# A change to a kernel

A Trainium2 kernel in raw Bass. Each change is traced through the code before it is run; then its result is given, and at the end why.

## The inputs

From the reference program:

~~~python
D_MODEL = 2048
BATCH = 1
SEQ = 256
DEPTH = 1
ATTN_HEAD_DIM = 64
D_ATTN = D_MODEL // 2
N_ATTN_HEADS = D_ATTN // ATTN_HEAD_DIM
ROT_DIM = ATTN_HEAD_DIM // 4
ROPE_THETA = 500000.0
DILATED_PATTERNS = ((128, 1), (512, 4), (2048, 16))
ATTN_BLOCK = 128
SSM_HEAD_DIM = 64
D_SSM = D_MODEL // 2
N_SSM_HEADS = D_SSM // SSM_HEAD_DIM
SSM_GROUPS = 4
SSM_STATE = 128
CONV_WIDTH = 4
SSD_CHUNK = 128
D_CONV = D_SSM + 2 * SSM_GROUPS * SSM_STATE
DT_MIN = 1e-3
DT_MAX = 1e-1
D_MIX = D_ATTN + D_SSM
D_IN = 3 * D_ATTN + D_SSM + D_CONV + N_SSM_HEADS
N_MEM = 256
N_CROSS_HEADS = 4
CROSS_HEAD_DIM = 128
D_CROSS = N_CROSS_HEADS * CROSS_HEAD_DIM
D_FF = 4 * D_MODEL
EPS = 1e-6
PLE_DIM = 256
RMS_EPS = 1e-6
N_HEADS = 16
QK_NOPE_DIM = 128
QK_ROPE_DIM = 64
V_HEAD_DIM = 128
QK_HEAD_DIM = QK_NOPE_DIM + QK_ROPE_DIM
Q_LORA_RANK = 768
KV_LORA_RANK = 512
ROPE_THETA_2 = 10000.0
Q_BLOCK = 128
D_RNN = D_MODEL
RNN_BLOCKS = 16
RNN_BLOCK_DIM = D_RNN // RNN_BLOCKS
LRU_C = 8.0
def setup_inputs(seed=0):
    out = dict(first_inputs(seed))
    for name, value in second_inputs(seed + 1).items():
        if name != "x":
            out[name + "_2"] = value
    return out
def setup_inputs(seed=0):
    import zlib
    import numpy as np
    out = dict(_drawn_inputs(seed))
    spreads = {}
    factors = {'g_q': 4.307,
     'g_k': 3.848,
     'g_attn_out': 3.756,
     'conv_b': 3.072,
     'g_ssm_out': 4.007,
     'g_cross': 8.0,
     'g_mem': 8.0,
     'g_cq': 8.0,
     'g_ck': 8.0,
     'g_mlp': 2.855,
     'b_gate_2': 62.296,
     'q_norm_2': 8.0,
     'kv_norm_2': 5.996,
     'conv_b_2': 41.584,
     'b_rg_a_2': 200.0,
     'b_rg_x_2': 64.0,
     'ple_norm_2': 200.0,
     'w_rg_a_2': 64.0,
     'w_rg_x_2': 7.306,
     'lru_lambda_2': 60.336,
     'ffn_norm_2': 8.0,
     'w_peer_q_2': 4.476,
     'peer_subkeys_2': 4.473,
     'peer_u_2': 4.93,
     'peer_v_2': 4.438,
     'p_2': 6.385,
     'w_ple_gate_2': 8.0,
     'w_ple_proj_2': 6.396}
    for name, (base, spread) in spreads.items():
        noise = np.random.default_rng([zlib.crc32(name.encode()), seed]).standard_normal(out[name].shape)
        drawn = base * np.exp(spread * noise) if base else spread * noise
        out[name] = jnp.asarray(drawn.astype(out[name].dtype))
    for name, factor in factors.items():
        out[name] = (out[name] * factor).astype(out[name].dtype)
    return out
~~~

## The kernel

This version passes the check below. Parts that the changes do not touch are left out, as marked.

~~~python
from contextlib import ExitStack
import numpy as np
import concourse.bass as bass
from concourse import mybir
F32 = mybir.dt.float32
U32 = mybir.dt.uint32
I32 = mybir.dt.int32
R32 = mybir.dt.float32r
ALU = mybir.AluOpType
ACT = mybir.ActivationFunctionType
AXX = mybir.AxisListType.X
NEG = -1e30
EPS = 1e-6
T = 256
# ... lines 15 to 41 left out
class Layer:
# ... lines 43 to 50 left out
    def done(self, c):
        b, j = divmod(c, self.per)
        return self.after(self.unit0 + (b + 1) * self.parts - 1, j)
    def end(self):
        return self.done0 + self.units * self.per
def stream():
    out, u, c, d = {}, 0, 0, 0
    for row in LAYERS:
        a = out[row[0]] = Layer(row, u, c, d)
        u, c, d = u + a.units, c + a.n, a.end()
    return out, u
def counted(items):
    at, out = 0, {}
    for name, n in items:
        out[name] = at
# ... lines 66 to 72 stand in the diff
SQ = counted([("g_mix", 4), ("mem", 4), ("attn", 2), ("ssm", 4), ("g_cross", 16),
              ("g_mlp", 16), ("attn_norm", 16), ("q_norm", 2), ("kv_norm", 1), ("ffn_norm", 16), ("ple_norm", 8),
              ("final", 16)])
HSQ = counted([("rope", 4), ("ck", 1), ("cq", 1)])
NORM = counted([("g_mix", 1), ("mem", 1), ("attn", 1), ("ssm", 4), ("g_cross", 1), ("g_mlp", 1), ("attn_norm", 1),
                ("q_norm", 1), ("kv_norm", 1), ("ffn_norm", 1), ("ple_norm", 1), ("final", 1)])
HEAD, EXP = {"attn": 0, "cross": 16, "mla": 20}, {"attn": 0, "mla": 16}
RXN = {"g_mix": 1, "g_cross": 3, "g_mlp": 4, "attn_norm": 5, "ffn_norm": 6, "ple_norm": 7}
NORMED = counted([(n, 16) for n in ("g_mix", "g_cross", "g_mlp", "attn_norm", "ffn_norm", "ple_norm")])
class Engine:
    def __init__(self, e, own=None):
        self.e, self.own, self.n, self.met, self.last = e, own, 0, {}, None
    def wait_ge(self, sem, n):
        if n > self.met.get(id(sem), 0):
            self.met[id(sem)] = n
            self.e.wait_ge(sem, n)
# ... lines 89 to 91 left out
    def done(self, ins, sig=None):
        if sig is None:
            self.n += 1
            sig = (self.own, self.n)
        ins.then_inc(sig[0], 1)
        self.last = sig
def step(g):
    if g is not None:
        next(g, None)
def drain(g):
    for _ in g:
# ... lines 103 to 113 left out
    for _ in g:
        step(g)
        yield
def build(nc, A, out):
    ctx = ExitStack()
    with ctx:
        def sb(name, shape, dt=F32):
            return ctx.enter_context(nc.sbuf_tensor(name, shape, dt))
        def sem(name):
            return ctx.enter_context(nc.semaphore(name))
        co, ncon = offsets(CONSTS)
        vo, nvec = offsets(VECS)
        L, NUNITS = stream()
        STREAM = [A[n][i] for n, a in L.items() for i in range(a.units)]
        X = sb("X", [128, 16, T])
        with nc.sbuf_tensor("HF", [128, 2, 16 * T], F32) as HF:
            pass
        HS = sb("HS", [128, 2, 16 * T], R32)
        with nc.sbuf_tensor("BIG", [128, 20480], F32) as BIG:
# ... lines 133 to 139 left out
        TMP = sb("TMP", [128, 2, 1024])
        RS = sb("RS", [128, 2, T])
        SM = sb("SM", [128, 512])
        GT = sb("GT", [128, T])
        KEEP = sb("KEEP", [128, 4, T])
        GA = sb("GA", [128, 2, 128])
        RX, CX = KEEP[:, 2, :], KEEP[:, 3, :]
        PS = [ctx.enter_context(nc.psum_tensor(f"ps{i}", [128, 512], F32)) for i in range(8)]
# ... lines 148 to 150 left out
        def score_bank(k):
            return PS[4 + k % 2][:, :]
        def con(name):
            o, n = co[name]
            return CON[:, o:o + n]
        def vec(name, i=0, n=1):
            o = vo[name][0] + i
            return VEC[:, o:o + n]
# ... lines 159 to 170 left out
        mix, hg = [bigr(4096, 16), bigr(8192, 16)], [hs[0], bigr(4096, 16)]
# ... lines 172 to 202 left out
        QP = HF[:, 0, 0:2048].rearrange("p (c t) -> p c t", t=T)
        K2 = HF[:, :, :].rearrange("p a b -> p (a b)")[:, 2048:6144].rearrange("p (c t) -> p c t", t=T)
        V2 = [HF[:, 1, 2048:4096], big(4096, 2048)]
        MP, MPT = [big(6144, 512), big(6656, 512), big(7168, 512)], TMP[:, 0, 0:384]
        HN = big(0, 4096).rearrange("p (i d) -> p i d", i=2)
        SC = big(4096, 4096).rearrange("p (i c n) -> p i c n", i=2, c=16)
# ... lines 209 to 214 stand in the diff
        EX = CS1[:, 0, :].bitcast(U32).rearrange("p (i k) -> p i k", i=2)
        DOT = CS1[:, 1, :].rearrange("p (i k) -> p i k", i=2)
        OUT = chunks(0, 16)
# ... lines 218 to 235 stand in the diff
        s_rg, s_trig, s_mask = sem("w_rg_in"), sem("trig2_in"), sem("mask2_in")
        s_sk, s_p = sem("subkeys_in"), sem("p_in")
        s_row = [sem(f"rows{i}_in") for i in range(5)]
        s_store = [sem(f"out{i}_stored") for i in range(4)]
        s_hi, s_lo, s_mm = sem("unit_high"), sem("unit_low"), sem("products_done")
        s_bank = [sem(f"bank{i}_evacuated") for i in range(3)]
        s_score, s_sfree = sem("score_filled"), [sem(f"score{i}_free") for i in range(2)]
        s_turn, s_tfree = sem("turn_filled"), sem("turn_free")
        s_out, s_ofree = sem("out_filled"), sem("out_free")
        s_square, s_sq, s_nfree = sem("squares_ready"), sem("squares_summed"), sem("norm_free")
        s_nhi, s_nlo, s_rx = sem("normed_high"), sem("normed_low"), sem("rstd_ready")
# ... lines 247 to 259 left out
                                                       sem("rg_exp"), sem("rg_arg"), sem("rg_sqrt"), sem("rg_scanned"))
        s_gelu, s_ym, s_gin, s_gate = sem("y_gelu"), sem("y_gated"), sem("gate_in"), sem("gate_sigmoid")
        s_yhi, s_ys = sem("y_high"), sem("y_cut")
        s_low, s_lowhi, s_lowcut = sem("low_scaled"), sem("low_high"), sem("low_cut")
# ... lines 264 to 270 stand in the diff
        s_ang, s_lin, s_lexp, s_alog = sem("angles_ready"), sem("log1p_in"), sem("log1p_exp"), sem("a_log_exp")
        s_halfhi, s_hsquare, s_hsum = sem("rms_high"), sem("head_squares"), sem("head_squares_summed")
        def rms_groups(nch):
            at, c = [], 0
            while c < nch:
                m = min(1 if c == 0 else 3 if c == 1 else 4, nch - c)
                at.append((c, m))
# ... lines 278 to 282 left out
        def sig_score(k):
            return s_sfree[k % 2], k // 2 + 1
# ... lines 285 to 291 left out
        def sync(e):
            for u in range(NUNITS):
# ... lines 294 to 296 left out
                if u == L["w2_low"].unit0 + 6:
# ... lines 298 to 301 left out
                    e.wait_ge(s_ofree, OUTS["attn"] + 16)
                    e.dma_start(con("mask"), A["mask2"]).then_inc(s_mask, 16)
# ... lines 304 to 312 left out
            for i in range(4):
                e.wait_ge(s_store[i], 16)
        @block.gpsimd
# ... lines 316 to 327 stand in the diff
                                     in_offset=bass.IndirectOffsetOnAxis(ap=EX[:, i, 16 * h + k:16 * h + k + 1], axis=0)
                                     ).then_inc(s_row[slot], 16)
        @block.tensor
        def tensor(e):
            pe = Engine(e)
            xbc, cut, xr, scanned, pq = [0], [False], [0], [0], [0]
            def mm(o, l, r, start, stop):
                return e.matmul(o, l, r, start=start, stop=stop, skip_group_check=True)
            def tr(o, i):
                k = i.shape[0]
                return e.transpose(o, i, con("ident")[0:k, 0:k])
            def bank_done(L, c):
                pe.wait_ge(*sig_bank(L, c))
            def score_free(k):
                if k >= 2:
                    pe.wait_ge(s_sfree[k % 2], k // 2)
# ... lines 344 to 373 left out
            def normed(name):
                def src(k):
                    pe.wait_ge(s_nlo, NORMED[name] + k + 1)
# ... lines 377 to 383 left out
            def ones(n, q, sq, m, first, last):
                if first:
                    pe.wait_ge(s_nfree, n)
                pe.wait_ge(s_square, q + 1)
                for k in range(m):
                    p = mm(norm_bank[:, 0:T], con("ones"), sq[:, k, :], first and k == 0, last and k == m - 1)
                p.then_inc(s_sq, 1)
            def norm_sum(name, j, m=1):
                ones(NORM[name], SQ[name] + j, sq_slot(j * m, m), m, j == 0, (j + 1) * m == 16)
# ... lines 393 to 397 left out
            def norm_end(name):
                for c in range(13, 16):
                    norm_sum(name, c)
            def columns(row, n, t):
                pe.wait_ge(s_rx, n)
                pe.wait_ge(s_tfree, t)
# ... lines 404 to 411 left out
            def head_rstd(nch, per, k, q):
                rows = nch * per
                sel, w = (con("sel2"), 30) if per == 2 else (con("sel1"), 3)
                score_free(k)
                for c in range(nch):
# ... lines 417 to 420 left out
                    if c % 4 == 3:
                        p.then_inc(s_score if c == nch - 1 else s_hsum, 1)
            def norm_rope():
                head_rstd(16, 2, SCORE["rope_rms"], HSQ["rope"])
                yield
                for c in range(16):
# ... lines 427 to 432 left out
                    p.then_inc(s_score, 1)
# ... lines 434 to 436 left out
                    else:
                        pe.wait_ge(*sig_score(k))
                    score_free(k + 1)
                    mm(score_bank(k + 1)[:, 0:T], con("rot1"), QK[:, c, :], True, True).then_inc(s_score, 1)
# ... lines 441 to 449 left out
            def before():
                yield from norm_rope()
                yield from mem_sums()
            def softmax_head(name, h, score, P, PT, causal, vl, lo, rows, ahead=2):
                k = SCORE[name] + h
                score_free(k)
                score(score_bank(k)).then_inc(s_score, 1)
# ... lines 457 to 460 left out
                pe.wait_ge(s_tfree, t)
# ... lines 462 to 465 left out
                pe.wait_ge(s_tfree, t + 1)
                pe.wait_ge(s_ofree, OUTS[name] + h)
# ... lines 468 to 475 left out
            def attn(h):
                c, lo = h // 2, 64 * (h % 2)
                def score(b):
# ... lines 479 to 487 left out
            def ssd_pre():
                for _ in range(4):
                    yield
                for s, src in enumerate((ACS, DT)):
                    pe.wait_ge(s_acs, 1)
                    pe.wait_ge(s_tfree, TURN["acs"] + s)
# ... lines 494 to 497 left out
            def turned(src, t):
                pe.wait_ge(s_tfree, t)
# ... lines 500 to 517 left out
            def ssd_head(h):
# ... lines 519 to 521 left out
                if h % 4 == 0:
# ... lines 523 to 527 left out
                    p.then_inc(s_score, 1)
                k += 1
                score_free(k)
                mm(score_bank(k)[:, 0:T], con("ident")[0:16, h:h + 1].to_broadcast([16, 128]), ACS, True,
                   True).then_inc(s_score, 1)
# ... lines 533 to 535 left out
                pe.wait_ge(s_tfree, t)
                mm(tr_bank[:, 0:64], BT[:, g * 128:g * 128 + 128], XW, True, True).then_inc(s_turn, 1)
                yield
                ob = out_bank[lo:lo + 64, 0:T]
                pe.wait_ge(s_tfree, t + 1)
                pe.wait_ge(s_ofree, OUTS["ssd"] + h)
                mm(ob[:, 0:128], XST[:, 0, h * 64:h * 64 + 64], WW[h % 2][:, 0:128], True, True)
                mm(ob[:, 128:T], XST[:, 1, h * 64:h * 64 + 64], WW[h % 2][:, 128:T], True, False)
                mm(ob[:, 128:T], PV, ECS[h % 3], False, True).then_inc(s_out, 1)
                yield
            def head_norm(name):
# ... lines 547 to 549 left out
                for c in range(4):
                    pe.wait_ge(s_rb, n)
                    score_free(k + 1 + c)
                    mm(score_bank(k + 1 + c)[:, 0:T], con("ident")[0:4, c:c + 1].to_broadcast([4, 128]), SM[0:4, 0:T], True,
                       True).then_inc(s_score, 1)
# ... lines 555 to 611 left out
            def cross(h):
                def score(b):
                    pe.wait_ge(*sig_score(SCORE["cq"] + 4))
# ... lines 615 to 629 left out
            def rglru():
                for c0 in range(0, 16, 4):
# ... lines 632 to 634 left out
                    for c in range(c0, c0 + 4):
# ... lines 636 to 640 left out
                        mm(score_bank(k)[:, T:2 * T], WRG[:, 2048 + c * 128:2048 + c * 128 + 128], XR[:, c, :], True,
                           True).then_inc(s_score, 1)
# ... lines 643 to 658 left out
            def rope2(k, buf):
                score_free(k)
                mm(score_bank(k)[:, 0:T], con("rot2"), buf, True, True).then_inc(s_score, 1)
# ... lines 662 to 677 left out
            def mla(h):
                lo = 64 * (h % 2)
                def score(b):
# ... lines 681 to 690 left out
            drain(pipeline(mla(h) for h in range(16)))
# ... lines 692 to 694 left out
            def rows():
                for _ in range(4):
                    yield
                pe.wait_ge(s_hk, 1)
# ... lines 699 to 704 left out
            def scoring():
                for h in range(8):
# ... lines 707 to 717 left out
                    p.then_inc(s_score, 1)
                    yield
            g_row, g_sc = rows(), scoring()
            def beside():
                while True:
                    step(g_row)
                    step(g_row)
                    step(g_sc)
                    yield
            def evac_pq(c):
                pq[0] = c + 1
# ... lines 729 to 747 stand in the diff
                if c:
                    gated(c - 1)
            dense(L["w2_pg"], cut_by(hg, s_nlo, lambda k: NORMED["ple_norm"] + k + 1), evac_pg)
            gated(15)
        @block.scalar
        def scalar(e):
            s = Engine(e, s_a)
            xbc, cut, xr, scanned, pq = [0], [False], [0], [0], [0]
            def act(o, i, f, sig=None, bias=0.0, scale=1.0, acc=None):
                s.prev()
                if acc is not None:
                    s.done(e.activation(o, i, f, bias=bias, scale=scale, accum_out=acc), sig)
                else:
                    s.done(e.activation(o, i, f, bias=bias, scale=scale), sig)
# ... lines 762 to 764 left out
            def bank_done(L, c):
                s.wait_ge(*sig_bank(L, c))
# ... lines 767 to 782 left out
            def normed_high(name, gain, c, m=1, fresh=None):
                n = NORMED[name]
                for j in range(c, c + m):
                    act(hn_of(name)[0][:, j, :], X[:, j, :], ACT.Identity, (s_nhi, n + j + 1), scale=vec(gain, j))
                if c >= 8:
                    s.wait_ge(s_sq, SQ[name] + (c - 8) // m + 1)
                act(sq_slot(c, m), X[:, c:c + m, :], ACT.Square, (s_square, SQ[name] + c // m + 1))
            def rstd(name, n, groups, dst, div):
                s.wait_ge(s_sq, groups)
# ... lines 792 to 798 stand in the diff
                    normed_high(name, name, c)
                return evac
            def angles():
                e.dma_start(MEM, A["memT"]).then_inc(s_mem, 16)
                for _ in range(6):
# ... lines 804 to 808 left out
            def head_rstd(src, nch, k, q, n, dst, rows):
# ... lines 810 to 813 left out
                s.wait_ge(s_score, k + 1)
# ... lines 815 to 823 left out
            def mem_sums():
                s.wait_ge(s_mem, 16)
                s.wait_ge(s_qkr, 16)
                for j in range(4):
                    if j >= 2:
                        s.wait_ge(s_sq, SQ["mem"] + j - 1)
# ... lines 830 to 835 left out
            def before():
                yield from norm_rope()
                yield from mem_sums()
            def softmax_head(name, h, P, PT, scale, masked, causal, o, lo, rows, ahead=2):
                k, n = SCORE[name] + h, HEAD[name] + h
                s.wait_ge(s_max, n + 1)
                for i in range(2):
                    d = den(h)
                    if masked:
                        act(P[:, i * T:i * T + T], P[:, i * T:i * T + T], ACT.Exp, (s_exp, EXP[name] + h + 1) if i else None,
                            bias=d[:, i:i + 1], acc=d[:, 2 + i:3 + i])
                    else:
                        if h >= 3:
                            s.wait_ge(s_turn, TURN[name] + h - 2)
                        act(P[:, i * T:i * T + T], score_bank(k)[:, i * T:i * T + T], ACT.Exp, sig_score(k) if i else None,
                            bias=d[:, i:i + 1], scale=scale, acc=d[:, 2 + i:3 + i])
# ... lines 852 to 855 left out
                if h:
                    s.wait_ge(s_out, OUTS[name] + h)
                copy(PT[:, 0:w], tr_bank[:, 0:w], (s_tfree, t + 1))
                yield
                s.wait_ge(s_out, OUTS[name] + h + 1)
# ... lines 861 to 887 left out
            def ssd_head(h):
                k, t = SCORE["ssd"] + h + h // 4 + 1, TURN["ssd0"] + h + 2 * (h // 8)
                s.wait_ge(s_seg, h + 1)
                if h >= 3:
                    s.wait_ge(s_out, OUTS["ssd"] + h - 2)
# ... lines 893 to 897 left out
                if h:
                    s.wait_ge(s_out, OUTS["ssd"] + h)
# ... lines 900 to 940 left out
            for i in range(4):
                e.dma_start(X[:, 4 * i:4 * i + 4, :], A["xT"][:, 4 * i:4 * i + 4, :]).then_inc(s_x[i], 16)
# ... lines 943 to 957 left out
            def evac_v(c):
                block, i = divmod(c, 2)
                s.wait_ge(s_mm, L["w_v"].done(c))
                s.wait_ge(s_tfree, TURN["rx"] + 1)
                act(VT[:, i, 256 * block:256 * block + 256], bank(L["w_v"], c)[:, 0:256], ACT.Identity, sig_bank(L["w_v"], c),
                    scale=SM[:, 289 + i:290 + i])
# ... lines 964 to 985 left out
            def evac_cv(c):
                block, i = divmod(c, 2)
                s.wait_ge(s_mm, L["w_cv"].done(c))
                s.wait_ge(s_tfree, TURN["mem"] + 1)
# ... lines 990 to 1026 left out
            def rglru():
                for c0 in range(0, 16, 4):
# ... lines 1029 to 1034 left out
                    for j in range(4):
                        k = SCORE["rglru"] + c0 + j
                        s.wait_ge(s_score, k + 1)
# ... lines 1038 to 1082 left out
            def evac_uq(c):
                s.wait_ge(s_mm, L["w2_uq"].done(c))
                copy(QN[:, c, :] if c < 16 else QP[:, c - 16, :], bank(L["w2_uq"], c)[:, 0:T], sig_bank(L["w2_uq"], c))
            dense(L["w2_uq"], evac_uq)
            def evac_k2(c):
                s.wait_ge(s_mm, L["w2_uk"].done(c))
                copy(K2[:, c, :], bank(L["w2_uk"], c)[:, 0:T], sig_bank(L["w2_uk"], c))
            dense(L["w2_uk"], evac_k2)
            def evac_v2(c):
                block, i = divmod(c, 2)
                s.wait_ge(s_mm, L["w2_uv"].done(c))
# ... lines 1094 to 1096 left out
            def mla(h):
                yield from softmax_head("mla", h, MP[h % 3], MPT, 192.0 ** -0.5, True, True, QN[:, h, :], 0, 128)
            drain(pipeline(mla(h) for h in range(16)))
# ... lines 1100 to 1110 left out
            def rows():
# ... lines 1112 to 1120 left out
            def scoring():
                for h in range(8):
# ... lines 1123 to 1125 left out
                    s.wait_ge(s_score, k + 1)
# ... lines 1127 to 1136 left out
            def evac_pq(c):
                pq[0] = c + 1
            dense(L["w_pq"], evac_pq, beside())
            drain(g_sc)
            s.wait_ge(s_mm, L["w_pq"].end())
            s.wait_ge(s_p, 16)
            copy(pin[0], PTF, (s_phi, 1))
            def evac_pr(c):
# ... lines 1145 to 1160 stand in the diff
                s.wait_ge(s_res, c + 1)
                if c >= 2:
                    s.wait_ge(s_sq, SQ["final"] + c - 1)
                act(tmp(c % 2)[:, 0, :], X[:, c, :], ACT.Square, (s_square, SQ["final"] + c + 1))
            dense(L["w2_pg"], evac_pg)
            rstd("final", 0, SQ["final"] + 16, RS[:, 0, :], 2048)
        @block.vector
        def vector(e):
            v = Engine(e, s_v)
            xbc, cut, xr, scanned, pq, rowed, late = [0], [False], [0], [0], [0], [False], [False]
            found = [0]
# ... lines 1172 to 1177 left out
            def tt(o, a, b, op, sig=None):
                v.prev()
                v.done(e.tensor_tensor(o, a, b, op), sig)
            def stt(o, a, s, b, op0, op1, sig=None):
                v.prev()
                v.done(e.scalar_tensor_tensor(out=o, in0=a, scalar=s, in1=b, op0=op0, op1=op1), sig)
# ... lines 1184 to 1186 left out
            def recip(o, i, sig=None):
                v.prev()
                v.done(e.reciprocal(o, i), sig)
# ... lines 1190 to 1195 left out
            def bank_done(L, c):
                v.wait_ge(*sig_bank(L, c))
# ... lines 1198 to 1212 left out
            def scaled(o, L, c, sig=None, rows=128):
                v.wait_ge(s_mm, L.done(c))
                tt(o, bank(L, c)[0:rows, 0:T], RX[0:rows, :], ALU.mult, sig or sig_bank(L, c))
            def normed_low(name, c):
                n = NORMED[name] + c + 1
                hi, lo = hn_of(name)
                v.wait_ge(s_nhi, n)
                stt(lo[:, c, :], X[:, c, :], vec(name, c), hi[:, c, :].bitcast(F32), ALU.mult, ALU.subtract, (s_nlo, n))
            def norm_end(name):
                normed_low(name, 15)
                v.wait_ge(s_nfree, NORM[name] + 1)
                recip(RX, RX, (s_rx, RXN[name]))
            def add_x(L, c):
                v.wait_ge(s_mm, L.done(c))
# ... lines 1227 to 1256 left out
            def head_rstd(k, dst, n):
                v.wait_ge(*sig_score(k))
                recip(dst, dst, (s_rb, n))
            def norm_rope():
                head_rstd(SCORE["rope_rms"], SM[0:32, 0:T], 1)
                yield
                for c in range(16):
                    k = SCORE["rope"] + 2 * c
                    v.wait_ge(s_score, k + 1)
# ... lines 1266 to 1271 left out
                    v.wait_ge(s_score, k + 2)
# ... lines 1273 to 1277 left out
            def mem_sums():
                for _ in range(4):
                    yield
                v.wait_ge(s_nfree, NORM["mem"] + 1)
# ... lines 1282 to 1286 left out
            def before():
                yield from norm_rope()
                yield from mem_sums()
            def softmax_head(name, h, P, ring, scale, mask, causal, ahead=2):
                k, n, t, d = SCORE[name] + h, HEAD[name] + h, TURN[name] + h, den(h)
                v.wait_ge(s_score, k + 1)
# ... lines 1293 to 1303 left out
                else:
                    v.wait_ge(*sig_score(k))
# ... lines 1306 to 1344 left out
            def ssd_b():
# ... lines 1346 to 1348 left out
                v.wait_ge(s_turn, TURN["bt"] + 1)
# ... lines 1350 to 1360 left out
            def ssd_head(h):
                g, c, lo = h // 4, h // 2, 64 * (h % 2)
                k, E_, W, ecs = SCORE["ssd"] + h + g, EE[h % 2], WW[h % 2], ECS[h % 3]
                if h % 4 == 0:
                    v.wait_ge(s_score, k + 1)
# ... lines 1366 to 1368 left out
                v.wait_ge(s_score, k + 1)
# ... lines 1370 to 1374 left out
                if h:
                    v.wait_ge(s_turn, TURN["ssd0"] + h + 2 * ((h - 1) // 8))
                ts(XW, XST[:, 0, h * 64:h * 64 + 64], E_[:, 127:128], DTT[:, 0, h:h + 1], ALU.mult, ALU.mult)
                if h >= 2:
                    v.wait_ge(s_out, OUTS["ssd"] + h - 1)
# ... lines 1380 to 1386 left out
                v.wait_ge(s_out, OUTS["ssd"] + h + 1)
# ... lines 1388 to 1393 left out
            def head_norm(name, src, g, n):
# ... lines 1395 to 1397 left out
                for c in range(4):
                    v.wait_ge(s_score, k + 2 + c)
# ... lines 1400 to 1402 left out
            def rms_steps(name, n, src, sums, r, gain, half, halves, hi, lo, sem, j0):
                for _ in range(sums):
                    yield
                v.wait_ge(s_nfree, NORM[name] + n + 1)
# ... lines 1407 to 1472 left out
            def evac_ck(c):
                v.wait_ge(s_mm, L["w_ck"].done(c))
                tt(CK[:, c, :], bank(L["w_ck"], c)[:, 0:T], KEEP[:, 0, :], ALU.mult, sig_bank(L["w_ck"], c))
            v.wait_ge(s_ofree, 16)
# ... lines 1477 to 1493 left out
            for half in range(2):
                up, down = L[f"w_up{half}"], L[f"w_down{half}"]
                def evac_up(c):
                    n, buf = 32 * half + c + 1, tmp(c % 2)
                    v.wait_ge(s_mm, up.done(c))
# ... lines 1499 to 1508 left out
            def rglru():
                for c0 in range(0, 16, 4):
# ... lines 1511 to 1514 left out
                    for j in range(4):
                        yield
                        v.wait_ge(*sig_score(SCORE["rglru"] + c0 + j))
# ... lines 1518 to 1551 left out
            def rope2(k, buf, sig):
                rt = TMP[:, 1, 0:T]
                v.wait_ge(s_score, k + 1)
# ... lines 1555 to 1562 left out
            def evac_yo(c):
                v.wait_ge(s_mm, L["w2_rnn_o"].done(c))
# ... lines 1565 to 1576 left out
            def mla(h):
                yield from softmax_head("mla", h, MP[h % 3], 3, 192.0 ** -0.5, con("mask"), True)
            drain(pipeline(mla(h) for h in range(16)))
# ... lines 1580 to 1583 left out
            def evac_ao(c):
                v.wait_ge(s_mm, L["w2_ao"].done(c))
# ... lines 1586 to 1593 left out
            def rows():
# ... lines 1595 to 1602 left out
            def top16(vals, v16, i16):
# ... lines 1604 to 1606 left out
                v.done(e.max_index(i16[:, 0:8], v16[:, 0:8], vals))
                yield
                v.prev()
                v.done(e.match_replace(vals, v16[:, 0:8], vals, -3e38))
                v.prev()
                v.done(e.max(v16[:, 8:16], vals))
                v.prev()
# ... lines 1614 to 1620 stand in the diff
                BV, BI = RT[:, 96:112], RT[:, 112:128].bitcast(U32)
# ... lines 1622 to 1627 stand in the diff
                copy(TOPF, TOPI)
                tt(CAND.rearrange("p (a b) -> p a b", a=16), TOPV[:, 0, :].unsqueeze(2).to_broadcast([128, 16, 16]),
                   TOPV[:, 1, :].unsqueeze(1).to_broadcast([128, 16, 16]), ALU.add)
                yield
# ... lines 1632 to 1641 left out
                total(I12, EQ, ALU.add)
                yield
                stt(I12[:, 0:16], I12[:, 0:16], 128.0, I12[:, 16:32], ALU.mult, ALU.add)
                ts(GA[:, i, 16 * h:16 * h + 16], BV, BV[:, 0:1], None, ALU.subtract)
                copy(EX[:, i, 16 * h:16 * h + 16], I12[:, 0:16], (s_ext, n + 1))
                found[0] = n + 1
            def arrived(q):
# ... lines 1649 to 1702 stand in the diff
                    step(g_row)
                    step(g_row)
                    step(g_ex)
                    yield
            def evac_pq(c):
                if c >= 8:
                    v.wait_ge(s_score, SCORE["score"] + c // 2 - 3)
                scaled(PQ[:, c % 8, :], L["w_pq"], c)
                pq[0] = c + 1
            dense(L["w_pq"], evac_pq, beside())
            late[0] = True
            v.wait_ge(s_phi, 1)
# ... lines 1715 to 1728 stand in the diff
                tt(PRJ[:, c, :], PRJ[:, c, :], GT[:, :], ALU.mult)
                tt(X[:, c, :], X[:, c, :], PRJ[:, c, :], ALU.add, (s_res, c + 1))
            dense(L["w2_pg"], evac_pg)
            v.wait_ge(s_nfree, NORM["final"] + 1)
            recip(RS[:, 0, :], RS[:, 0, :])
            for c in range(16):
                stt(OUT[:, c, :], X[:, c, :], vec("final_norm", c), RS[:, 0, :], ALU.mult, ALU.mult,
# ... lines 1736 to 1774 left out
def kernel(**inp):
# ... lines 1776 to 1833 left out
    vec = {
# ... lines 1835 to 1856 left out
~~~

## The check

Each version is built for the chip and then run in the instruction-level simulator with its race detector on. The run must end, and the outputs must be finite and agree with the reference within bounds. A version can fail by a data race, a semaphore race, a deadlock, NaN or inf, wrong values, a read of memory that it has not written, or a refusal by the build. The simulator fills memory that was never written with NaN and refuses most reads of bytes that still belong to an earlier tile.

## Change 1, to the kernel above

~~~diff
--- before.py
+++ after.py
@@ -66,7 +66,7 @@
         at += n
     return out
 SCORE = counted([("rope_rms", 1), ("rope", 32), ("attn", 16), ("ssd", 20), ("ck", 5), ("cq", 5), ("cross", 4),
-                 ("rglru", 16), ("kr", 1), ("qp", 8), ("mla", 16), ("score", 8), ("acc", 8)])
+                 ("rglru", 16), ("kr", 1), ("qp", 8), ("mla", 16), ("score", 8)])
 TURN = counted([("rx", 1), ("mem", 1), ("acs", 2), ("attn", 16), ("bt", 1), ("xst0", 2), ("ssd0", 8), ("xst4", 2),
                 ("ssd8", 8), ("cross", 4), ("mla", 16), ("rows", 8)])
 OUTS = counted([("attn", 16), ("ssd", 16), ("cross", 4), ("mla", 16)])
@@ -209,6 +209,8 @@
         ACC = HF[:, 1, :].rearrange("p (i d) -> p i d", i=2)
         PQ, SK, HK = chunks(8192, 8), big(10240, 2048), chunks(14336, 16)
         ROWS = [big(12288 + 2048 * i, 2048) for i in range(4)] + [HF[:, 0, 0:2048]]
+        DIAG = [HF[:, 0, 3584 + 128 * i:3712 + 128 * i] for i in range(4)]
+        SQT = [TMP[:, 1, 512 * j:512 * j + 512].rearrange("p (c t) -> p c t", c=4) for j in range(2)]
         PTF = HF[:, 0, 3072:3584].rearrange("p (c t) -> p c t", t=T)
         PRJ = chunks(8192, 16)
         RT = TMP[:, 0, :]
@@ -218,18 +220,27 @@
         def den(h):
             return SM[:, 256 + 8 * (h % 4):264 + 8 * (h % 4)]
         def gates(n):
-            h, i = divmod(n, 2)
-            o = 384 + 2 * (8 * i + h)
+            i, h = divmod(n, 8)
+            o = 384 + 2 * n
             return GA[:, i, 16 * h:16 * h + 16], DOT[:, i, 16 * h:16 * h + 16], SM[:, o:o + 2]
-        gathers = [("u", 0, k) for k in range(16)]
-        for n in range(1, 16):
-            gathers += [("u", n, k) for k in range(16)] + [("v", n - 1, k) for k in range(16)]
-        gathers += [("v", 15, k) for k in range(16)]
-        taken, place, used = {g: q for q, g in enumerate(gathers)}, [], [[] for _ in ROWS]
-        for q in range(len(gathers)):
-            s = q % 4 if q < 32 else (q + 2) % 5
-            place.append((s, len(used[s]) + 1, used[s][-1] if used[s] else None))
-            used[s].append(q)
+        us, vs = [[(x, n, k) for n in range(16) for k in range(16)] for x in ("u", "v")]
+        gathers = []
+        for a in range(256):
+            gathers.append(us[a])
+            while vs and a >= 16 * vs[0][1] + 17 and (256 - len(vs)) * 224 < (a - 31) * 240:
+                gathers.append(vs.pop(0))
+        gathers += vs
+        taken = {g: q for q, g in enumerate(gathers)}
+        def by_vector(g):
+            return g[0] == "u" or g[2] % 4 == 3
+        place, used, turn, seen = [], [[] for _ in ROWS], [], [0, 0]
+        for q, g in enumerate(gathers):
+            b = q % 4 if q < 32 else (q + 2) % 5
+            place.append((b, len(used[b]) + 1, used[b][-1] if used[b] else None))
+            used[b].append(q)
+            seen[by_vector(g)] += 1
+            turn.append(seen[by_vector(g)])
+        HALF0 = taken["v", 7, 15]
         s_con, s_vec, s_pos, s_mem = sem("con_in"), sem("vec_in"), sem("positions_in"), sem("mem_in")
         s_x = [sem(f"x{i}_in") for i in range(4)]
         s_w = [sem(f"raw{i}_in") for i in range(NRAW)]
@@ -264,7 +275,9 @@
         s_kr, s_qp = sem("kr_roped"), sem("qp_roped")
         s_ohi, s_os, s_mixin, s_mixhi, s_mix = (sem("o_high"), sem("o_cut"), sem("mix_in"), sem("mix_high"),
                                                 sem("mix_cut"))
-        s_hk, s_ext, s_used = sem("hk_ready"), sem("experts_found"), sem("rows_used")
+        s_hk, s_ext = sem("hk_ready"), sem("experts_found")
+        s_vused, s_pused, s_diag, s_gates = sem("rows_used_by_vector"), sem("rows_used_by_tensor"), sem("diagonal"), sem("gates")
+        s_acc, s_tb, s_tbf = sem("values_joined"), sem("values_turned"), sem("values_added")
         s_gexp, s_gact = sem("gates_exp"), sem("acts_gelu")
         s_phi, s_pin, s_sig, s_res = sem("p_high"), sem("p_cut"), sem("ple_sigmoid"), sem("ple_added")
         s_pout = sem("out_ready")
@@ -316,12 +329,12 @@
         def gpsimd(e):
             e.wait_ge(s_turn, TURN["rows"] + 8)
             for q, (table, n, k) in enumerate(gathers):
-                h, i = divmod(n, 2)
+                i, h = divmod(n, 8)
                 slot, count, before = place[q]
                 if table == "u" and k == 0:
                     e.wait_ge(s_ext, n + 1)
                 if before is not None:
-                    e.wait_ge(s_used, before + 1)
+                    e.wait_ge(s_vused if by_vector(gathers[before]) else s_pused, turn[before])
                 elif slot == 4:
                     e.wait_ge(s_mm, L["w_pq"].end())
                 e.indirect_dma_start(out=ROWS[slot], out_offset=None, in_=A["peer_" + table],
@@ -729,19 +742,56 @@
             dense(L["w_pq"], normed("ffn_norm"), evac_pq, beside())
             drain(g_sc)
             dense(L["w2_pp"], cut_by(pin, s_pin, lambda k: 1))
-            for j in range(8):
-                k = SCORE["acc"] + j
-                score_free(k)
-                for c in (2 * j, 2 * j + 1):
-                    for i in range(2):
-                        pe.wait_ge(s_used, taken["v", 14 + i, 15] + 1)
-                        p = tr(score_bank(k)[:, c % 2 * T + i * 128:c % 2 * T + i * 128 + 128],
-                               ACC[:, i, c * 128:c * 128 + 128])
-                p.then_inc(s_score, 1)
-                if j >= 3:
-                    norm_sum("ple_norm", j - 3, 2)
-            for j in range(5, 8):
-                norm_sum("ple_norm", j, 2)
+            def value(q, n, k):
+                i, slot, p = n // 8, place[q][0], turn[q]
+                if (n, k) == (0, 0):
+                    pe.wait_ge(s_sfree[0], SCORE["score"] // 2 + 4)
+                    pe.wait_ge(s_sfree[1], SCORE["score"] // 2 + 4)
+                    pe.wait_ge(s_tfree, TURN["rows"] + 8)
+                    pe.wait_ge(s_ofree, OUTS["mla"] + 16)
+                if (n, k) == (8, 0):
+                    for c in (13, 14, 15):
+                        bank_done(L["w2_pp"], c)
+                    pe.wait_ge(s_nfree, NORM["ple_norm"])
+                pe.wait_ge(s_diag, p)
+                pe.wait_ge(s_row[slot], 16 * place[q][1])
+                for b in range(4):
+                    m = mm(PS[4 - 4 * i + b][:, :], DIAG[(p - 1) % 4], ROWS[slot][:, 512 * b:512 * b + 512], n % 8 + k == 0,
+                           n % 8 == 7 and k == 14)
+                m.then_inc(s_pused, 1)
+            def turned_values(i, j):
+                pe.wait_ge(s_acc, 4 * i + 4 if i == 0 else 5 + j)
+                if j >= 2:
+                    pe.wait_ge(s_tbf, 4 * i + j - 1)
+                for c in range(4):
+                    p = tr(PS[4 + j % 2][:, 128 * c:128 * c + 128], ACC[:, i, 512 * j + 128 * c:512 * j + 128 * c + 128])
+                p.then_inc(s_tb, 1)
+            def half_sum(i, j):
+                q = SQ["ple_norm"] + 4 * i + j
+                pe.wait_ge(s_square, q + 1)
+                for c in range(4):
+                    p = mm(PS[7][:, 128 * i:128 * i + 128], con("ones"), SQT[j % 2][:, c, :], j + c == 0, j == 3 and c == 3)
+                p.then_inc(s_sq, 1)
+            for q, (table, n, k) in enumerate(gathers):
+                if not by_vector(gathers[q]):
+                    value(q, n, k)
+                if q == HALF0 + 8:
+                    turned_values(0, 0)
+                    turned_values(0, 1)
+                if q == HALF0 + 16:
+                    turned_values(0, 2)
+                    turned_values(0, 3)
+                    half_sum(0, 0)
+                    half_sum(0, 1)
+                if q == HALF0 + 24:
+                    half_sum(0, 2)
+                    half_sum(0, 3)
+            for j in range(4):
+                turned_values(1, j)
+                if j >= 2:
+                    half_sum(1, j - 2)
+            half_sum(1, 2)
+            half_sum(1, 3)
             def gated(c):
                 ones(NORM["final"], SQ["final"] + c, tmp(c % 2), 1, c == 0, c == 15)
             def evac_pg(c):
@@ -792,7 +842,7 @@
                 act(dst, norm_bank[:, 0:T], ACT.Sqrt, (s_nfree, NORM[name] + n + 1), bias=con("eps"), scale=1.0 / div)
             def norm_end(name):
                 s.wait_ge(s_nlo, NORMED[name] + 16)
-                rstd(name, 0, SQ[name] + (4 if name == "g_mix" else 8 if name == "ple_norm" else 16), RX, 2048)
+                rstd(name, 0, SQ[name] + (4 if name == "g_mix" else 16), RX, 2048)
             def residual(name, L, war=None):
                 def evac(c):
                     bank_done(L, c)
@@ -1145,16 +1195,35 @@
                 s.wait_ge(s_mm, L["w2_pp"].done(c))
                 copy(PRJ[:, c, :], bank(L["w2_pp"], c)[:, 0:T], sig_bank(L["w2_pp"], c))
             dense(L["w2_pp"], evac_pr)
-            for n in range(16):
+            def half_square(i, j):
+                s.wait_ge(s_tbf, 4 * i + j + 1)
+                if j >= 2:
+                    s.wait_ge(s_sq, SQ["ple_norm"] + 4 * i + j - 1)
+                act(SQT[j % 2], X[:, 4 * j:4 * j + 4, 128 * i:128 * i + 128], ACT.Square,
+                    (s_square, SQ["ple_norm"] + 4 * i + j + 1))
+            for q, (table, n, k) in enumerate(gathers):
                 g, d, r = gates(n)
-                s.wait_ge(s_ext, n + 1)
-                act(g, g, ACT.Exp, (s_gexp, n + 1), acc=r[:, 0:1])
-                s.wait_ge(s_used, taken["u", n, 15] + 1)
-                act(d, d, ACT.Gelu_apprx_tanh, (s_gact, n + 1))
-            for j in range(8):
-                s.wait_ge(*sig_score(SCORE["acc"] + j))
-                normed_high("ple_norm", "ple_norm", 2 * j, 2)
-            norm_end("ple_norm")
+                if table == "u" and k == 15:
+                    s.wait_ge(s_ext, n + 1)
+                    act(g, g, ACT.Exp, (s_gexp, n + 1), acc=r[:, 0:1])
+                    s.wait_ge(s_vused, turn[q])
+                    act(d, d, ACT.Gelu_apprx_tanh, (s_gact, n + 1))
+                if not by_vector(gathers[q]):
+                    s.wait_ge(s_gates, n + 1)
+                    if turn[q] > 4:
+                        s.wait_ge(s_pused, turn[q] - 4)
+                    act(DIAG[(turn[q] - 1) % 4], con("ident"), ACT.Identity, (s_diag, turn[q]), scale=g[:, k:k + 1])
+                if q in (HALF0 + 12, HALF0 + 20):
+                    for j in range(2):
+                        half_square(0, j + 2 * (q == HALF0 + 20))
+            for j in range(4):
+                half_square(1, j)
+                for c in range(4 * j, 4 * j + 4):
+                    act(hg[0][:, c, :], X[:, c, :], ACT.Identity, (s_nhi, NORMED["ple_norm"] + c + 1),
+                        scale=vec("ple_norm", c))
+            s.wait_ge(s_nlo, NORMED["ple_norm"] + 16)
+            s.wait_ge(s_sq, SQ["ple_norm"] + 8)
+            act(RX, PS[7][:, 0:T], ACT.Sqrt, (s_nfree, NORM["ple_norm"] + 1), bias=con("eps"), scale=1.0 / 2048)
             def evac_pg(c):
                 bank_done(L["w2_pg"], c)
                 act(GT[:, :], GT[:, :], ACT.Sigmoid, (s_sig, c + 1))
@@ -1614,7 +1683,7 @@
                 v.done(e.max_index(i16[:, 8:16], v16[:, 8:16], vals))
                 yield
             def route(n):
-                h, i = divmod(n, 2)
+                i, h = divmod(n, 8)
                 TOPV = RT[:, 0:32].rearrange("p (c k) -> p c k", k=16)
                 TOPI = RT[:, 32:64].bitcast(U32).rearrange("p (c k) -> p c k", k=16)
                 TOPF = RT[:, 64:96].rearrange("p (c k) -> p c k", k=16)
@@ -1622,6 +1691,8 @@
                 PI, PF, I12 = RT[:, 128:160].bitcast(U32), RT[:, 160:192], RT[:, 192:224]
                 CAND, EQ = RT[:, 256:512], RT[:, 512:1024].rearrange("p (k j) -> p k j", j=16)
                 EQ4 = EQ.rearrange("p (a k) j -> p a k j", a=2)
+                while pq[0] < 2 * h + 2:
+                    yield
                 v.wait_ge(*sig_score(SCORE["score"] + h))
                 for half in range(2):
                     yield from top16(SC[:, i, 2 * h + half, :], TOPV[:, half, :], TOPI[:, half, :])
@@ -1649,54 +1720,67 @@
                 slot, count, _ = place[q]
                 v.wait_ge(s_row[slot], 16 * count)
                 v.prev()
-                return ROWS[slot], (s_used, q + 1)
-            def dot(n, k):
-                h, i = divmod(n, 2)
-                row, sig = arrived(taken["u", n, k])
+                return ROWS[slot], (s_vused, turn[q])
+            def dot(q, n, k):
+                i, h = divmod(n, 8)
+                row, sig = arrived(q)
                 v.done(e.tensor_tensor_reduce(row, row, HN[:, i, :], 1.0, 0.0, ALU.mult, ALU.add,
                                               DOT[:, i, 16 * h + k:16 * h + k + 1]), sig)
-            def values(n):
-                h, i = divmod(n, 2)
+            def gated(n):
                 g, d, r = gates(n)
                 v.wait_ge(s_gexp, n + 1)
                 recip(r[:, 1:2], r[:, 0:1])
                 v.wait_ge(s_gact, n + 1)
-                stt(g, g, r[:, 1:2], d, ALU.mult, ALU.mult)
-                for k in range(16):
-                    row, sig = arrived(taken["v", n, k])
-                    c = GA[:, i, 16 * h + k:16 * h + k + 1]
-                    if h == 0 and k == 0:
-                        v.done(e.tensor_scalar(ACC[:, i, :], row, c, None, ALU.mult), sig)
-                    else:
-                        v.done(e.scalar_tensor_tensor(out=ACC[:, i, :], in0=row, scalar=c, in1=ACC[:, i, :], op0=ALU.mult,
-                                                      op1=ALU.add), sig)
-                    yield
+                stt(g, g, r[:, 1:2], d, ALU.mult, ALU.mult, (s_gates, n + 1))
+            def value(q, n, k):
+                i, h = divmod(n, 8)
+                row, sig = arrived(q)
+                c = GA[:, i, 16 * h + k:16 * h + k + 1]
+                if h == 0 and k == 3:
+                    v.done(e.tensor_scalar(ACC[:, i, :], row, c, None, ALU.mult), sig)
+                else:
+                    v.done(e.scalar_tensor_tensor(out=ACC[:, i, :], in0=row, scalar=c, in1=ACC[:, i, :], op0=ALU.mult,
+                                                  op1=ALU.add), sig)
+            def joined(i, b):
+                v.wait_ge(s_pused, turn[taken["v", 8 * i + 7, 14]])
+                o = ACC[:, i, 512 * b:512 * b + 512]
+                tt(o, o, PS[4 - 4 * i + b][:, :], ALU.add, (s_acc, 4 * i + b + 1))
+            def added(i, j):
+                v.wait_ge(s_tb, 4 * i + j + 1)
+                x = X[:, 4 * j:4 * j + 4, 128 * i:128 * i + 128]
+                tt(x, x, PS[4 + j % 2][:, :].rearrange("p (c t) -> p c t", c=4), ALU.add, (s_tbf, 4 * i + j + 1))
             def chain():
                 for n in range(16):
                     yield from route(n)
             def experts():
-                routes, ready = chain(), []
+                routes, gate_at = chain(), {}
+                for n in range(16):
+                    gate_at[max(taken["u", n, 15] + 3, 32) if n < 15 else taken["u", 15, 15] + 1] = n
                 while not rowed[0]:
                     yield
-                for n in range(16):
-                    while found[0] <= n:
-                        if pq[0] < n // 2 * 2 + 2:
+                for q, (table, n, k) in enumerate(gathers):
+                    if q in gate_at:
+                        while not late[0]:
                             yield
-                        else:
-                            step(routes)
-                    for k in range(16):
-                        dot(n, k)
-                        if not late[0] or k % 2 or k == 0:
-                            step(routes)
+                        gated(gate_at[q])
+                    if table == "u":
+                        while found[0] <= n:
+                            if pq[0] < n % 8 * 2 + 2:
+                                yield
+                            else:
+                                step(routes)
+                        dot(q, n, k)
+                        step(routes)
+                    elif by_vector(gathers[q]):
+                        value(q, n, k)
+                    if q == HALF0 + 4:
+                        for b in range(4):
+                            joined(0, b)
+                    if q in (HALF0 + 12, HALF0 + 20):
+                        for j in range(2):
+                            added(0, j + 2 * (q == HALF0 + 20))
+                    if by_vector(gathers[q]):
                         yield
-                    while late[0] and ready:
-                        for j, _ in enumerate(values(ready.pop(0))):
-                            if j % 2:
-                                step(routes)
-                            yield
-                    ready.append(n)
-                for n in ready:
-                    yield from values(n)
             g_row, g_ex = rows(), experts()
             def beside():
                 while True:
@@ -1715,14 +1799,16 @@
             tt(pin[1], PTF, pin[0].bitcast(F32), ALU.subtract, (s_pin, 1))
             dense(L["w2_pp"])
             drain(g_ex)
-            for j in range(8):
-                v.wait_ge(s_score, SCORE["acc"] + j + 1)
-                tt(X[:, 2 * j:2 * j + 2, :], X[:, 2 * j:2 * j + 2, :],
-                   score_bank(SCORE["acc"] + j).rearrange("p (c t) -> p c t", t=T), ALU.add, sig_score(SCORE["acc"] + j))
-                for c in (2 * j - 1, 2 * j):
-                    if c >= 0:
+            for b in range(4):
+                joined(1, b)
+            for j in range(5):
+                if j < 4:
+                    added(1, j)
+                if j:
+                    for c in range(4 * j - 4, 4 * j):
                         normed_low("ple_norm", c)
-            norm_end("ple_norm")
+            v.wait_ge(s_nfree, NORM["ple_norm"] + 1)
+            recip(RX, RX, (s_rx, RXN["ple_norm"]))
             def evac_pg(c):
                 scaled(GT[:, :], L["w2_pg"], c)
                 v.wait_ge(s_sig, c + 1)
~~~

### Trace

1. Hunks in order.
 - SCORE loses ("acc", 8).
 - New views: DIAG at HF[:, 0, 3584:4096], SQT over TMP[:, 1, :].
 - gates(n) uses i, h = divmod(n, 8). The gather list is rebuilt, with by_vector, place and turn, and HALF0.
 - s_used becomes s_vused, s_pused, s_diag, s_gates; s_acc, s_tb, s_tbf are new.
 - gpsimd waits on the consumer's own counter.
 - tensor: value() into PS[4..7] then PS[0..3], turned_values in PS[4]/PS[5], half_sum in PS[7].
 - scalar: diagonals, half squares, RX from PS[7].
 - vector: a quarter of the value rows, plus joined, added and a pq guard in route.

2. Gather order. For a = 0..31 nothing pops: at a = 31 the test is 0 < 0. At a = 32 the tests 0 < 240 and 224 < 240 pop two, so u32 is q 32 and v(0,0), v(0,1) are q 33, 34. At a = 33, 448 < 480 pops one. At a = 150, 119·240/224 = 127.5, so 128 are popped; u150 is q 277 and v(7,15) is q 278 = HALF0. At a = 255 the tally reaches 240, and the n = 15 values follow. All 512 entries are present.

3. Are gates ready before values? gate_at holds 32 → 0 and 34 → 1. v(0,0) at q 33 follows gate 0. v(n,0) needs a ≥ 16n+17, and u(n,15) is a = 16n+15. Even with no pop between, q0+1 and q0+2 are u entries and v(n,0) is q0+3; the gate runs at the top of iteration q0+3. Gate 15 sits at taken["u",15,15]+1, before any v(15,·). Closed.

4. Slots. q = 32 takes (34)%5 = 4 and waits for w_pq's end; q = 33 takes slot 0 with before = 28, q = 34 slot 1 with before = 29. Each wait names s_vused or s_pused at turn[before]. Both counters rise one per consumed entry, on one engine, in q order. PE signals on the fourth matmul; the Trainium skill (TensorE) says MATMULs complete in program order, so that covers all four row reads. s_row[slot] grows only after the prior occupant was consumed, so 16·count cannot be filled by a later gather.

5. Could the new guards loop for ever? In experts, `while found[0] <= n` steps routes without yielding when pq[0] ≥ n%8*2+2. For n = 8 this holds at pq 2 while route 5 would yield at pq < 12. But q ≥ 32 is entered only through gate_at[32], which yields until late[0], when pq[0] is 16. Before that n is 0 or 1, whose guards equal route's. Closed.

6. Diagonal ring. scalar writes DIAG[(turn-1)%4] after s_gates n+1 and, for turn > 4, s_pused turn-4. Turn 5 reuses entry 0 after product 1. PE waits s_diag p. The operand is ident scaled per partition by g, so out[t, d] = g[t]·row[t, d]. Both operands are fp32 SBUF and the output is 512 fp32, one bank. DIAG overlays the last chunks of hs[0]. The last ffn-high reader there is w_pq, which scalar has waited out with `L["w_pq"].end()`. PTF stops at 3584 and ROWS[4] at 2048.

7. Accumulation. PE takes k%4 ≠ 3; start is true only at n%8+k == 0, stop at n%8 == 7, k == 14, a PE entry. Vector initialises ACC at h == 0, k == 3, its first entry of each half. 12 + 4 rows per n cover all 16. One group per bank and nothing else in those banks, so the has_written rule holds.

8. Bank ownership. SCORE["score"] = 124, so k = 130 and 131 signal 66 on each s_sfree; value waits 62+4 = 66. It also waits s_tfree rows+8 and s_ofree mla+16. (8,0) waits the last three w2_pp evacuations and s_nfree. The definitions of bank, norm_bank, tr_bank and out_bank are left out; three s_bank semaphores and score banks 4 and 5 agree with 0..2 for layers, and the two wait groups fit norm_bank at 3 and turn/out at 6 and 7.

9. Middle join. v(8,0) is q 280 and writes PS[0..3] while vector at q 282 reads PS[4..7] after s_pused of v(7,14): separate banks. PE at q 286 waits s_acc 4, then transposes into PS[4], PS[5]; vector at q 290 adds and raises s_tbf to 2; PE at q 294 waits 1 and 2 for j = 2, 3. Scalar squares at q 290; half_sum(0,0), (0,1) follow at 294. At q 298 scalar waits s_sq base+1, base+2, met by 294. Sums 2, 3 are at 302. Every wait points to a smaller or equal q and the equal one is scalar on vector only: no cycle.

10. PS[7] is rewritten by half_sum(0,0). Is joined(0,3)'s read finished? PE had waited s_acc 4. Half 1's start clears bits of the whole bank, but half 0 is complete and, as the Trainium skill's PSUM page states, the data stays. Scalar reads 0:256 after s_sq base+8. Closed.

11. Tail. joined(1,b) gives s_acc 5..8, PE waits 5+j, so block j is joined before its transpose. PS[4] reuse at (1,0): s_acc 5 follows added(0,3) on vector, whose instructions are chained by prev. half_square(1,0) has no s_sq wait for SQT[0]; its s_tbf 5 wait descends from a PE transpose issued after half_sum(0,3), and PE completes in order. Scalar j = 2 needs half_sum(1,0), which follows turned(1,2), needing s_tbf 5 and s_acc 7: met. Vector's normed_low c 0..3 needs s_nhi that scalar gives after s_tbf 5 alone. No cycle.

12. hg[0] is written over ROWS[4], PTF and DIAG. The first write follows s_tbf 5, hence all PE products and vector's last rows. SC under hg[1] was last used by routes, earlier on vector itself. RX is overwritten after s_nlo 16. w2_pg's first product waits s_nlo, after all joined reads of PS[0..3]; ones("final") waits the new s_nfree.

13. Semantics and counts. i is the token half everywhere: gates, dot, value, EX, SC, and X[:, 4j:4j+4, 128i:128i+128]. gates' offset 384+2n equals 384+2(8i+h). SQ["ple_norm"] keeps 8 entries, 4i+j covers 0..7. SQT[1] ends before final's tmp writes, since scalar waited base+8. TMP[:, 1, :] has no printed user during routing; RT is TMP[:, 0, :].

14. Weighing. No fault stands. The riskiest access is the takeover of all eight banks by value products, closed by the waits at (0,0) and (8,0), with the bank names' definitions unseen. Next is SQT[0] reuse in half 1, closed by `s.wait_ge(s_tbf, 4 * i + j + 1)`. The forecast is a pass.

Verdict before the run: it passes the check (chance of passing: 82 in 100).

### Result

The version passed the check. It also gave the right result on a Trainium2 chip.

## Why change 1 passed

A near version deadlocked:

~~~text
DeadlockException: Deadlock detected!
simulate(): machine quiescent with 40 timeline(s) still parked — deadlock:
  core 0 I-1488: parked on SemWait { wait: SyncWait { sync_type: semaphore, id: 128, ant_name: Some("unit_low"), wait_mode: sem_ge_imm, wait_value: Some(712), wait_reg: None }, receive_overhead_ns: 0 }
  core 0 I-1631: parked on SemWait { wait: SyncWait { sync_type: semaphore, id: 197, ant_name: Some("rows_used_by_vector"), wait_mode: sem_ge_imm, wait_value: Some(1), wait_reg: None }, receive_overhead_ns: 8 }
[cut]
~~~

From that version to this one:

~~~diff
--- before.py
+++ after.py
@@ -1692,4 +1692,6 @@
                 CAND, EQ = RT[:, 256:512], RT[:, 512:1024].rearrange("p (k j) -> p k j", j=16)
                 EQ4 = EQ.rearrange("p (a k) j -> p a k j", a=2)
+                while pq[0] < 2 * h + 2:
+                    yield
                 v.wait_ge(*sig_score(SCORE["score"] + h))
                 for half in range(2):
~~~

The fragile place is `route(n)`, a generator whose body ends with no yield after `found[0] = n + 1`. When `step(routes)` finishes `route(0)`, `chain()` enters `route(1)` in the same call, before the first `dot`.

Change 1 makes the order `i, h = divmod(n, 8)`, so `route(1)` belongs to head 1. Without the guard it emits `v.wait_ge(*sig_score(SCORE["score"] + h))` at once. Head 1 needs chunks 2 and 3 of `PQ`, which vector itself writes in `evac_pq`. `experts` may enter `route(0)` with `pq[0]` at 2, so those writes stand later in vector's own program, behind the wait.

`while pq[0] < 2 * h + 2: yield` in `route` holds the wait back until the chunks are issued. The check in `experts` covers only the `n` being asked for, not the run-on into the next route.

The message fits. I-1631, likely a gather, is parked on `rows_used_by_vector` at 1: not even the first `dot` had completed. I-1488 on `unit_low` is likely the sync engine, whose next weight load waits for a cut from vector.

In the kernel before the change, `h, i = divmod(n, 2)` gave `route(1)` head 0 as well, so this first run-on was harmless. The deciding rule comes from the code: an in-order program must not wait on work it issues later.

The trace in hindsight. The forecast was right. Step 5 came nearest: it examined the guards and correctly found that they cannot spin for ever, but it never asked what emitted order the new guard in `route` prevents, and step 14 ranked bank takeover as riskiest instead. Step 9 is false in "the equal one is scalar on vector only": `pe.wait_ge(s_diag, p)` makes tensor wait on scalar at the same q; no cycle follows, since scalar's `s_pused` wait is four products back. The other recounts hold, among them q 278, q 280, 66 and `s_acc` 7. Step 8 rested on the left-out bank definitions; the pass agrees with them in the simulator and in the reported chip run.

To carry over. When a change reorders work emitted by interleaved generators, check where one generator runs on into the next without a yield, and whether a wait emitted there depends on work the same engine issues later.
